# A change to a kernel

A Trainium2 kernel in raw Bass. Each change is traced through the code before it is run; then its result is given, and at the end why.

## The inputs

From the reference program:

~~~python
D_MODEL = 1024
BATCH = 1
SEQ = 256
DEPTH = 2
BRANCH_W = 512
N_BRANCH = 3
GM_GROUPS = 4
GM_GROUP_W = BRANCH_W // GM_GROUPS
GM_CHUNK = 128
RET_HEADS = 4
RET_HD = BRANCH_W // RET_HEADS
RET_CHUNK = 128
ROPE_BASE = 10000.0
GDN_HEADS = 4
GDN_HD = BRANCH_W // GDN_HEADS
GDN_CHUNK = 64
CONV_K = 3
EPS = 1e-6
IN_SPLITS = (BRANCH_W,) * 3 + (BRANCH_W,) * 4 + (BRANCH_W,) * 4 + (GDN_HEADS,) * 4
IN_COLS = sum(IN_SPLITS)
IN_OFFSETS = tuple(int(o) for o in np.cumsum(IN_SPLITS)[:-1])
F32 = jnp.float32
N_HYB = (DEPTH + 1) // 2
N_REC = DEPTH // 2
NORM_EPS = 1e-6
CONV_K_2 = 4
D_FF = 2816
D_SSM = D_MODEL
SSM_HEAD_DIM = 64
SSM_HEADS = D_SSM // SSM_HEAD_DIM
SSM_GROUPS = 2
SSM_STATE = 128
SSM_CONV_DIM = D_SSM + 2 * SSM_GROUPS * SSM_STATE
SSD_CHUNK = 128
FOX_HEAD_DIM = 128
FOX_HEADS = 8
D_FOX = FOX_HEADS * FOX_HEAD_DIM
Q_BLOCK = 128
HYB_IN = D_SSM + SSM_CONV_DIM + SSM_HEADS + 3 * D_FOX + FOX_HEADS
D_RNN = D_MODEL
RNN_BLOCKS = 8
RG_LRU_C = 8.0
def setup_inputs(seed=0):
    out = dict(first_inputs(seed))
    for name, value in second_inputs(seed + 1).items():
        if name != "x":
            out[name + "_2"] = value
    return out
def setup_inputs(seed=0):
    import zlib
    import numpy as np
    out = dict(_drawn_inputs(seed))
    spreads = {}
    factors = {'gm_ln_b': 6.426, 'rec_b_a_2': 30.761, 'rec_b_x_2': 8.0}
    for name, (base, spread) in spreads.items():
        noise = np.random.default_rng([zlib.crc32(name.encode()), seed]).standard_normal(out[name].shape)
        drawn = base * np.exp(spread * noise) if base else spread * noise
        out[name] = __import__('jax').numpy.asarray(drawn.astype(out[name].dtype))
    for name, factor in factors.items():
        out[name] = (out[name] * factor).astype(out[name].dtype)
    return out
~~~

## The kernel

This version passes the check below. Parts that the changes do not touch are left out, as marked.

~~~python
from contextlib import ExitStack
import concourse.bass as bass
from concourse import mybir
import numpy as np
F32 = mybir.dt.float32
F32R = mybir.dt.float32r
I32 = mybir.dt.int32
ALU = mybir.AluOpType
ACT = mybir.ActivationFunctionType
AX = mybir.AxisListType
P = 128
S = 256
M = S // P
D = 1024
DEPTH = 2
BW = 512
NH = 4
HD = 128
FF = 2816
EPS = 1e-6
UNIT = 2048
RAW_SLOTS = 3
SPLIT_SLOTS = 3
KD = D // P
# ... lines 25 to 31 left out
    units = [min(per, chunks - c) for c in range(0, chunks, per)]
# ... lines 33 to 180 left out
    def wait(self, name, k=1):
        self.seen[name] = self.seen.get(name, 0) + k
        self.eng.wait_ge(self.sems[name], self.seen[name])
    def sig(self, ins, name):
        ins.then_inc(self.sems[name], 1)
        self.wait(name)
    def step(self, ins):
        self.sig(ins, self.own)
# ... lines 189 to 191 left out
        self.evacs = {"evac_act": 0, "evac_dve": 0}
        self.history = []
def program(nc, x_in, weights, params, wide, token_mix, gate_mix, const, dist, out):
    NU = weights.shape[0]
    with ExitStack() as ctx:
        def sb(name, shape, dt=F32):
            return ctx.enter_context(nc.sbuf_tensor(name, shape, dt))
        SEMS = (
# ... lines 200 to 206 left out
            "ot_ready", "out_landed", "out_read", "ov_done", "params_landed", "params_used", "probs_ready",
            "probs_t", "probs_t_read", "product_sq", "qk_done", "qk_ready", "qs_done", "r_ready", "rec_out",
            "rope_done", "row_done", "rs_ready", "rv_ready", "sc_masked", "sc_ready", "small_done",
# ... lines 210 to 216 stand in the diff
        raw = sb("raw", [P, RAW_SLOTS, UNIT])
        wh = sb("wh", [P, SPLIT_SLOTS, UNIT], F32R)
# ... lines 219 to 231 left out
        pg = ctx.enter_context(nc.psum_tensor("pg", [P, 4, 512], F32))
# ... lines 233 to 240 left out
        def V(off, n=1024):
            return arena[:, off:off + n]
        def heads(ap, n=NH):
            return ap.rearrange("p (h e) -> p h e", h=n)
        def fp(name):
            return par[:, FP[name][0]:FP[name][1]]
        def spar(name):
            return par[:, SP[name][0]:SP[name][1]]
# ... lines 249 to 254 left out
        def half(i):
# ... lines 256 to 259 left out
        def times(ap, n):
            return ap.unsqueeze(1).broadcast_to([ap.shape[0], n, ap.shape[1]])
        SS, RS, SS4, SX4 = sm[:, 0:2], sm[:, 2:4], sm[:, 4:8], sm[:, 940:944]
        SB, SBH, SD, VH = sm[:, 948:950], sm[:, 950:952], sm[:, 952:954], sm[:, 954:956]
# ... lines 264 to 291 left out
        NMAX, RSUM = sm[:, 600:616], sm[:, 616:632]
# ... lines 293 to 312 left out
        FOX_Q, FOX_K, FOX_V, REC_GATE = xn[:, :], V(2048, 2048), V(4096, 2048), V(2048, 2048)
# ... lines 314 to 320 left out
        REC_BLOCKS = column_halves(REC_GATE, ACT.Gelu_apprx_tanh)
        IN_SCAN = 3 + 4 * 2 + 3
        PREPARE_AFTER_SCAN = 8 * KD - (3 + 5 + 3 + 3 + 2 + 1 + 1 + 4 + 4 + 2 * 5) - IN_SCAN - 4 - 4
        DIST, MASKS, LN_GAINS, TOKEN_MIX = spare(plainh, 8), V(12288, 2048), V(8192), V(9216, 512)
# ... lines 325 to 331 stand in the diff
            return slice(m * P, (m + 1) * P)
        block = ctx.enter_context(nc.Block())
        @block.tensor
        def _(pe):
# ... lines 336 to 342 left out
            def prepare(n):
                for _ in range(n):
# ... lines 345 to 349 left out
                    pair, slot, i = st.block % 2, st.used % SPLIT_SLOTS, k % 4
# ... lines 351 to 354 left out
                    if i == 3:
                        last.then_inc(sem["unit_used"], 1)
# ... lines 357 to 368 left out
                    groups["waited"] = need
            def products(pair, slot, w, i, ch, m, start, stop):
# ... lines 371 to 377 stand in the diff
                    for u, chs in enumerate(units):
                        if m == 0:
                            pe.wait_ge(sem["split_low"], first + u + 1)
                        for i, ch in enumerate(chs):
                            last = products(pair, (first + u) % SPLIT_SLOTS, w, i, ch, m, begin and n == 0,
                                            end and n == sum(map(len, units)) - 1)
                            n += 1
                            if m == 0 and done and n == sum(map(len, units)):
# ... lines 386 to 395 stand in the diff
                        pe.wait_ge(sem[st.history[-2][0]], st.history[-2][1])
                    pair = st.block % 2
                    last_block = tail is not None and b == len(widths) - 1
                    chs, units = chunk0, []
# ... lines 400 to 403 left out
                    plain = units[:len(units) - by_tile]
                    for u, chs in enumerate(plain):
                        slot = st.used % SPLIT_SLOTS
                        pe.wait_ge(sem["split_low"], st.used + 1)
# ... lines 408 to 431 stand in the diff
                        c.wait("x_ready")
                        tile_groups(0, dst, n - 5)
                return between
            def tile_groups(m, dst, b):
                for g in (2 * b, 2 * b + 1):
                    n = groups["made"]
                    if n - 3 > groups["waited"]:
                        pe.wait_ge(sem["tr_low"], n - 3)
                        groups["waited"] = n - 3
                    for j in range(2):
                        last = pe.transpose(ps[:, bank_of(n), j * P:(j + 1) * P],
                                            x[:, m, (2 * g + j) * P:(2 * g + j + 1) * P], ident)
                        group_of[(dst + 2 * g + j, m)] = n + 1
                    last.then_inc(sem["tr_done"], 1)
                    groups["made"] = n + 1
# ... lines 447 to 461 left out
            def transpose_split(src, chunks, dst=0, drain=True):
                transpose_groups(src, range(chunks // 2), dst)
                if drain and groups["made"] > groups["waited"]:
                    pe.wait_ge(sem["tr_low"], groups["made"])
                    groups["waited"] = groups["made"]
            def small_gemm(n):
                c.wait("small_w_low")
                for m in range(M):
                    for k in range(KD):
                        last = split_product(ps[:, m, 0:n], hTh[:, k, m * P:(m + 1) * P], hTl[:, k, m * P:(m + 1) * P],
                                             swh[:, k * n:(k + 1) * n], swl[:, k * n:(k + 1) * n], k == 0, k == KD - 1)
                last.then_inc(sem["small_done"], 1)
            def features_of_x(dst=0):
# ... lines 475 to 482 stand in the diff
                    pe.wait_ge(sem["evac_act"], st.evacs["evac_act"] - 2 + t)
                    if t == 2:
                        c.wait("conv_read")
                    src = rawp[t].rearrange("p (m d) -> p m d", m=M)
# ... lines 487 to 496 left out
                for t in range(3):
# ... lines 498 to 501 left out
                    src = cvp[t].rearrange("p (h s) -> p h s", h=NH)
# ... lines 503 to 589 left out
                for t in range(4):
# ... lines 591 to 618 left out
                    c.wait("vn_ready")
# ... lines 620 to 628 left out
            def retention():
# ... lines 630 to 640 left out
                c.wait("y_ready")
# ... lines 642 to 677 left out
            def merge_out(l):
                gemm(D, (512,) * 2, ("evac_act",) * 2)
                gmlp(l)
                gemm(D, (512,), ("evac_act",))
                c.wait("y_ready", 2)
# ... lines 683 to 705 stand in the diff
                def late():
                    pe.wait_ge(sem["evac_dve"], hidden_done)
                    transpose_groups(hid, LATE, 0)
                hidden_done = st.evacs["evac_dve"]
                gemm(FF, (512,) * 2, ("evac_dve",) * 2, between=late,
                     tail=(lambda n: None) if following is None else first_tile(following))
            def hybrid():
# ... lines 713 to 716 left out
                pe.wait_ge(sem["evac_act"], st.evacs["evac_act"])
# ... lines 718 to 789 left out
                pe.wait_ge(sem["evac_act"], st.evacs["evac_act"])
# ... lines 791 to 824 left out
                                first_tile(X_AT), 1, "tile_done")
# ... lines 826 to 829 left out
            def out_half(pair, half_, chunk0, turn):
                for u in range(2):
# ... lines 832 to 838 left out
                    last.then_inc(sem["unit_used"], 1)
                    st.used += 1
                    if turn and u == turn - 1:
                        c.wait("y_ready")
# ... lines 843 to 872 left out
            def recurrent():
                gemm(D, (512,) * 2, ("evac_act",) * 2, head=True)
                pe.wait_ge(sem["evac_act"], st.evacs["evac_act"])
# ... lines 876 to 885 left out
                pe.wait_ge(sem["mix_landed"], 16 * (DEPTH + 1))
# ... lines 887 to 895 left out
                pe.wait_ge(sem["evac_act"], st.evacs["evac_act"])
# ... lines 897 to 906 left out
                groups["made"] += 2
# ... lines 908 to 918 stand in the diff
            recurrent()
            ffn()
        @block.scalar
        def _(act):
            c = Counter(act, sem, "act_step")
            st = Stream()
            def pump(to):
                while st.split < min(to, NU):
                    u = st.split
                    slot = u % SPLIT_SLOTS
                    act.wait_ge(weight_landed[u % RAW_SLOTS], 16 * (u // RAW_SLOTS + 1))
                    if u >= SPLIT_SLOTS:
                        act.wait_ge(sem["unit_used"], u - SPLIT_SLOTS + 1)
                    act.activation(wh[:, slot, :], raw[:, u % RAW_SLOTS, :], ACT.Copy).then_inc(sem["split_high"], 1)
                    st.split += 1
            def gemm(rows_, widths, evacs, read=None):
                for i, (w, by) in enumerate(zip(widths, evacs)):
                    st.used += len(units_of(rows_, w))
                    pump(st.used + 2)
                    if by == "evac_act":
                        act.wait_ge(sem["unit_used"], st.used)
                        read(i, 2 * (st.block % 2), w).then_inc(sem["evac_act"], 1)
                    st.evacs[by] += 1
                    st.block += 1
                pump(st.used + 3)
# ... lines 944 to 947 left out
            def prepare(n):
# ... lines 949 to 952 left out
                if prepared[0] // KD > before // 2:
                    first, second, f = plan[before // 2]
                    act.wait_ge(sem["unit_used"], st.used - (prepared[0] // 4) % 2)
                    pair = 2 * (st.block % 2)
                    c.step(act.activation(first, pg[:, pair, :], f, scale=RS[:, 0:1]))
                    act.activation(second, pg[:, pair + 1, :], f, scale=RS[:, 1:2])\
                       .then_inc(sem["evac_act"], 1)
# ... lines 960 to 962 left out
            def split_groups(gs, dst, gain=None):
                for g in gs:
                    bank = bank_of(made[0])
                    made[0] += 1
                    c.wait("tr_done")
                    if gain is None:
                        last = act.activation(hTh[:, dst + 2 * g:dst + 2 * g + 2, :],
                                              ps[:, bank, :].rearrange("p (k s) -> p k s", k=2), ACT.Copy)
                    else:
                        for j in range(2):
                            k = 2 * g + j
                            last = act.activation(hTh[:, dst + k, :], ps[:, bank, j * S:(j + 1) * S], ACT.Copy,
                                                  scale=gain(k))
                    last.then_inc(sem["tr_high"], 1)
            def transpose_split(chunks, dst, gain=None):
                split_groups(range(chunks // 2), dst, gain)
            def features_of_x(gain, dst=0):
                for b in range(2):
                    c.wait("x_ready")
                    for m in range(M):
                        last = act.activation(xn[:, 0:512], x[:, m, 512 * b:512 * b + 512], ACT.Square,
                                              accum_out=SX4[:, 2 * b + m:2 * b + m + 1])
                        if 2 * b + m < 3:
                            c.step(last)
                    if b:
                        last.then_inc(sem["x_squares"], 1)
                    split_groups((2 * b, 2 * b + 1), dst, gain)
                pump(st.used + 3)
                c.wait("rs_ready")
# ... lines 992 to 998 left out
            def gdn():
# ... lines 1000 to 1086 left out
                act.activation(Lm, o_acc, ACT.Square).then_inc(sem["sq_done"], 1)
# ... lines 1088 to 1098 left out
            def merge_out():
# ... lines 1100 to 1110 left out
                gemm(BW, (512,) * 2, ("evac_dve",) * 2)
                first_used = st.evacs["evac_dve"]
                gemm(BW, (512,) * 2, ("evac_dve",) * 2)
# ... lines 1114 to 1121 stand in the diff
                    last = act.activation(V(0, 512), pg[:, pair + m, :], ACT.Square,
                                          accum_out=SS4[:, 2 * i + m:2 * i + m + 1])
                    c.sig(last, "product_sq")
# ... lines 1125 to 1137 left out
            def tile_split(m, gain, dst, b):
                for g in (2 * b, 2 * b + 1):
                    bank = bank_of(made[0])
                    made[0] += 1
                    c.wait("tr_done")
                    for j in range(2):
                        k = 2 * g + j
# ... lines 1145 to 1152 stand in the diff
                    if (m, b) != (1, 1):
# ... lines 1154 to 1176 stand in the diff
                    for b in range(2):
                        tile_split(1, gain, dst, b)
                    tile_squares(1)
                    c.wait("rs_var")
                    act.activation(RSD, RS, ACT.Sqrt).then_inc(sem["rs_sd"], 1)
# ... lines 1182 to 1190 stand in the diff
                    gemm(D, (w, w), ("evac_act", "evac_dve"),
                         lambda i, pair, w: read_pair(hid[:, :, at_:at_ + w], pair, ACT.Silu, w))
                    at_ += w
                    if j:
                        split_groups([g for g in EARLY if g // 2 == j - 1], 0)
                gemm_out(FF, lambda: split_groups(LATE, 0))
            def hybrid():
# ... lines 1198 to 1236 left out
                for h in range(9):
# ... lines 1238 to 1242 left out
                    if h < 8:
                        c.wait("logits_ready")
                        pr = fox_probs(h)
                        c.step(act.activation(pr[:, 0:P], pr[:, 0:P], ACT.Exp, bias=NMAX[:, 2 * h:2 * h + 1],
                                              accum_out=RSUM[:, 2 * h:2 * h + 1]))
                        act.activation(pr[:, P:3 * P], pr[:, P:3 * P], ACT.Exp, bias=NMAX[:, 2 * h + 1:2 * h + 2],
                                       accum_out=RSUM[:, 2 * h + 1:2 * h + 2]).then_inc(sem["probs_ready"], 1)
# ... lines 1250 to 1254 left out
                act.wait_ge(sem["evac_act"], st.evacs["evac_act"])
                act.activation(HYB_Z, HYB_Z, ACT.Silu).then_inc(sem["z_ready"], 1)
                pump(st.used + 4)
                c.wait("o_sq")
                for m in range(M):
                    for g in range(2):
                        last = act.activation(V(6144, 512),
                                              xs[:, 512 * (2 * m + g):512 * (2 * m + g) + 512], ACT.Square,
                                              accum_out=SS4[:, 2 * m + g:2 * m + g + 1])
# ... lines 1264 to 1270 left out
            def recurrent():
# ... lines 1272 to 1301 left out
                    act.activation(hTh[:, 4 * i:4 * i + 4, :], V(8192 + 1024 * i).rearrange("p (n s) -> p n s", n=4),
                                   ACT.Copy).then_inc(sem["tr_high"], 1)
# ... lines 1304 to 1318 stand in the diff
            ffn()
            act.wait_ge(sem["params_landed"], 16 * 3)
            next_x(gains(rp("g0")), X_AT)
# ... lines 1322 to 1328 left out
        def _(dve):
            c = Counter(dve, sem, "dve_step")
            st = Stream()
            tt, ts, stt = dve.tensor_tensor, dve.tensor_scalar, dve.scalar_tensor_tensor
            def pump(to):
                while st.split < min(to, NU):
                    u = st.split
                    slot = u % SPLIT_SLOTS
                    dve.wait_ge(sem["split_high"], u + 1)
                    tt(wl[:, slot, :], raw[:, u % RAW_SLOTS, :], wh[:, slot, :], ALU.subtract)\
                        .then_inc(sem["split_low"], 1)
                    st.split += 1
            def gemm(rows_, widths, evacs, read=None):
                for i, (w, by) in enumerate(zip(widths, evacs)):
                    st.used += len(units_of(rows_, w))
                    pump(st.used + 2)
                    if by == "evac_dve":
                        if read is not None:
                            dve.wait_ge(sem["unit_used"], st.used)
                            last = read(i, 2 * (st.block % 2), w)
                            if last is not None:
                                c.sig(last, "evac_dve")
                    st.evacs[by] += 1
                    st.block += 1
                pump(st.used + 3)
# ... lines 1354 to 1363 left out
            def split_groups(gs, dst, gain=None):
# ... lines 1365 to 1378 left out
            def transpose_split(chunks, dst, gain=None):
                split_groups(range(chunks // 2), dst, gain)
            def features_of_x(gain, dst=0):
                split_groups(range(KD // 2), dst, gain)
                pump(st.used + 3)
                c.wait("x_squares")
                c.step(tt(RS, SX4[:, 0:2], SX4[:, 2:4], ALU.add))
                rstd_of(RS, D, "rs_ready")
            def small_w(n, name):
                c.wait("small_w_high")
                tt(swl[:, 0:KD * n], name[:, 0:KD * n], swh[:, 0:KD * n], ALU.subtract).then_inc(sem["small_w_low"], 1)
            def rstd_of(ss, n, done="dve_step"):
                w = ss.shape[1]
                y, t, h = NEWTON[:, 0:w], NEWTON[:, 16:16 + w], NEWTON[:, 32:32 + w]
                c.step(ts(ss, ss, 1.0 / n, EPS, ALU.mult, ALU.add))
                ts(h, ss, -0.5, None, ALU.mult)
                c.step(ts(y.bitcast(I32), ss.bitcast(I32), 1, None, ALU.logical_shift_right))
                c.step(ts(y.bitcast(I32), y.bitcast(I32), -1.0, float(0x5F3759DF), ALU.mult, ALU.add))
                for i in range(3):
                    c.step(tt(t, y, y, ALU.mult))
# ... lines 1399 to 1404 stand in the diff
            ret_qk_read = [0]
            def retention_masks(l, hs):
# ... lines 1407 to 1416 left out
            def gdn(l):
# ... lines 1418 to 1420 left out
                for m in range(M):
                    src = ps[:, m, 0:16].rearrange("p (d t h) -> p d t h", d=2, t=2)
# ... lines 1423 to 1427 left out
                stt(ABS, TOT, -1.0, TOT, ALU.mult, ALU.max).then_inc(sem["gate_abs"], 1)
                w = fp("conv")
                for t in range(3):
                    c.wait("conv_tr")
                    acc = cvp[t].rearrange("p (h s) -> p h s", h=NH)
                    src = [ps[:, 2 * (t % 2) + h // 2, (h % 2) * S:(h % 2 + 1) * S] for h in range(NH)]
# ... lines 1434 to 1452 left out
                for t, dst in enumerate((qn, kn)):
# ... lines 1454 to 1458 left out
                    src = ps[:, 2 * t:2 * t + 2, :].rearrange("p m (h e) -> p (m h) e", h=NH)
# ... lines 1460 to 1547 left out
                    dve.tensor_copy(VN, ps[:, 0, :]).then_inc(sem["vn_ready"], 1)
# ... lines 1549 to 1590 left out
            def delta_result():
                dve.wait_ge(sem["evac_act"], ret_qk_read[0])
# ... lines 1593 to 1599 left out
                tt(o_acc, o_acc, DELTA_Z, ALU.mult).then_inc(sem["y_ready"], 1)
# ... lines 1601 to 1611 left out
            def retention():
# ... lines 1613 to 1640 left out
                last.then_inc(sem["y_ready"], 1)
            def gmlp_values(l):
                dve.wait_ge(sem["evac_act"], st.evacs["evac_act"])
                dve.wait_ge(sem["wide_landed"], 16 * (l + 1))
# ... lines 1645 to 1661 left out
            def gmlp():
                c.wait("mix_done")
                for m in range(M):
                    for g in range(NH):
                        o = 512 * m + g * P
# ... lines 1667 to 1673 stand in the diff
                            dve.wait_ge(sem["evac_act"], st.evacs["evac_act"])
                        g = V(2048 + 2048 * (n % 2), 2048).rearrange("p (m d) -> p m d", m=M)
                        o = slice(512 * i, 512 * i + 512)
                        dst = V(0 if n == 0 else 6144, 2048).rearrange("p (m d) -> p m d", m=M)
                        last = tt(dst[:, :, o], g[:, :, o], pg[:, pair:pair + 2, :], ALU.mult)
                        if n == 2:
                            c.sig(last, "evac_dve")
                            y = V(0, 2048).rearrange("p (m d) -> p m d", m=M)
                            tt(y[:, :, o], y[:, :, o], dst[:, :, o], ALU.add).then_inc(sem["y_ready"], 1)
# ... lines 1683 to 1692 left out
                dve.engine_nop().then_inc(sem["params_used"], 1)
                gemm(D, (512,), ("evac_act",))
                gemm(BW, (512,) * 2, ("evac_dve",) * 2, read_branch(0))
                gemm(BW, (512,) * 2, ("evac_dve",) * 2, read_branch(1))
# ... lines 1697 to 1720 stand in the diff
                        st.used += 1
                        if between and i == 0 and n == 1:
                            pump(st.used + 2)
                            between()
                    if i == 0:
                        pump(st.used + 2)
                        dve.wait_ge(sem["wide_landed"], 16 * (DEPTH + 1 + posts[0]))
                        posts[0] += 1
                        pair = 2 * (st.block % 2)
                        dve.wait_ge(sem["unit_used"], st.used)
                        for m in range(M):
                            c.wait("product_sq")
# ... lines 1733 to 1739 left out
            def tile_split(m, gain, dst, b):
                for g in (2 * b, 2 * b + 1):
                    bank = bank_of(made[0])
                    made[0] += 1
                    c.wait("tr_high")
                    for j in range(2):
                        k = 2 * g + j
# ... lines 1747 to 1757 stand in the diff
                c.step(stt(TERM[:, m:m + 1], r, r, VH[:, m:m + 1], ALU.mult, ALU.mult))
# ... lines 1759 to 1774 stand in the diff
                    pump(st.used + 3)
                    c.wait("x_squares")
                    c.step(tt(RS, SX4[:, 0:2], SX4[:, 2:4], ALU.add))
# ... lines 1778 to 1781 left out
                    c.step(tt(TERM, RECIP, RECIP, ALU.mult))
                    c.step(tt(TERM, TERM, RSH, ALU.mult))
# ... lines 1784 to 1792 stand in the diff
                    dve.wait_ge(sem["evac_act"], st.evacs["evac_act"])
                    for m in range(M):
                        last = stt(hid[:, m, at_:at_ + w], pg[:, pair + m, 0:w], RS[:, m:m + 1], hid[:, m, at_:at_ + w],
# ... lines 1796 to 1803 left out
            def hybrid():
# ... lines 1805 to 1816 left out
                stt(SEXP, SAB, -1.0, SAB, ALU.mult, ALU.max).then_inc(sem["gate_abs"], 1)
                w, b = spar("conv"), spar("conv_b")
                cv = V(3072, 3072).rearrange("p (k s) -> p k s", k=12)
                for g in range(6):
                    c.wait("conv_tr")
                    ks = (2 * g, 2 * g + 1)
                    src = {k: ps[:, g % 4, (k % 2) * S:(k % 2 + 1) * S] for k in ks}
# ... lines 1824 to 1849 left out
                dve.wait_ge(sem["back_read"], DEPTH + 1)
# ... lines 1851 to 1906 left out
                last.then_inc(sem["y_ready"], 1)
# ... lines 1908 to 1919 left out
            def recurrent():
# ... lines 1921 to 1923 left out
                for g in range(4):
                    c.wait("conv_tr")
                    ks = (2 * g, 2 * g + 1)
                    src = {k: ps[:, g, (k % 2) * S:(k % 2 + 1) * S] for k in ks}
# ... lines 1928 to 1973 left out
            dve.wait_ge(sem["x_landed"], 16)
            for b in range(2):
# ... lines 1976 to 1997 stand in the diff
            dve.engine_nop().then_inc(sem["params_used"], 1)
            ffn()
            dve.wait_ge(sem["params_landed"], 16 * 3)
# ... lines 2001 to 2008 left out
        def _(sp):
            sp.dma_start(x[:, :, :], x_in.rearrange("a (m p) d -> p (a m) d", p=P)).then_inc(sem["x_landed"], 16)
            sp.dma_start(par[:, :], params[0]).then_inc(sem["first_params_landed"], 16)
# ... lines 2012 to 2016 left out
        def _(pool):
            c = Counter(pool, sem, None)
            pool.dma_start(ident, const[:, 0:P]).then_inc(sem["ident_landed"], 16)
# ... lines 2020 to 2026 stand in the diff
                pool.dma_start(TOKEN_MIX, token_mix[l]).then_inc(sem["mix_landed"], 16)
                if l == DEPTH - 1:
                    pool.wait_ge(sem["mix_done"], DEPTH)
# ... lines 2030 to 2038 stand in the diff
                                   gate_mix.rearrange("t p n -> p t n")).then_inc(sem["mix_landed"], 16)
                    c.wait("params_used")
                    pool.dma_start(par[:, :], params[3]).then_inc(sem["params_landed"], 16)
            y = out.rearrange("a (m p) d -> p (a m) d", p=P)
            c.wait("x_ready", 2)
            pool.dma_start(y[:, 0, :], x[:, 0, :]).then_inc(sem["out_landed"], 16)
            for b in range(2):
                c.wait("x_ready")
# ... lines 2047 to 2064 left out
~~~

## The check

Each version is built for the chip and then run in the instruction-level simulator with its race detector on. The run must end, and the outputs must be finite and agree with the reference within bounds. A version can fail by a data race, a semaphore race, a deadlock, NaN or inf, wrong values, a read of memory that it has not written, or a refusal by the build. The simulator fills memory that was never written with NaN and refuses most reads of bytes that still belong to an earlier tile.

## Change 1, to the kernel above

~~~diff
--- before.py
+++ after.py
@@ -210,7 +210,7 @@
             "small_read", "small_w_high", "small_w_low", "split_high", "split_low", "sq_done", "sq_free",
             "sq_ready", "ssd_decay", "ssd_done", "ssd_mask", "state_ready", "state_scaled", "sv_done",
             "sd_ready", "sb_ready", "rs_sd", "rs_var", "tile_done", "tr_done", "tr_high", "tr_low", "u_ready", "u_sqrt", "unit_used", "uw_done", "v_ready", "vd_ready",
-            "vn_ready", "wide_landed", "ws_done", "z_ready", "x_landed", "x_ready", "x_squares", "y_ready",
+            "vn_ready", "wide_landed", "ws_done", "z_ready", "x_landed", "x_sum", "x_ready", "x_squares", "y_ready",
         )
         sem = {n: ctx.enter_context(nc.semaphore(n)) for n in SEMS}
         weight_landed = [ctx.enter_context(nc.semaphore(f"weight_landed{i}")) for i in range(RAW_SLOTS)]
@@ -325,7 +325,7 @@
         X_AT = KF - KD
         EARLY = range(X_AT // 2)
         LATE = range(X_AT // 2, KF // 2)
-        GROUPS_BEFORE_HYB = DEPTH * 14 + 15 + 8
+        GROUPS_BEFORE_HYB = DEPTH * 18 + 15 + 4
         def bank_of(n):
             return (n + (n >= GROUPS_BEFORE_HYB)) % 4
         def tile(m):
@@ -371,7 +371,7 @@
                 low_parts_of(ch, m)
                 return split_product(pg[:, 2 * pair + m, 0:w], hTh[:, ch, tile(m)], hTl[:, ch, tile(m)],
                                      wh[:, slot, i * w:(i + 1) * w], wl[:, slot, i * w:(i + 1) * w], start, stop)
-            def tile_after_tile(pair, w, units, begin, end, between, during, done=None):
+            def tile_after_tile(pair, w, units, begin, end, between, during, done=None, both=None):
                 first = st.used
                 for m in range(M):
                     n = 0
@@ -386,10 +386,13 @@
                                 last.then_inc(sem[done], 1)
                             if m == 1 and i == len(chs) - 1:
                                 last.then_inc(sem["unit_used"], 1)
-                            if m == during and between:
+                            if between and m == during:
                                 between(n)
+                            if both and m != during:
+                                both(n)
                 st.used += len(units)
-            def gemm(rows_, widths, evacs, chunk0=0, between=None, after=2, head=False, tail=None):
+            def gemm(rows_, widths, evacs, chunk0=0, between=None, after=2, head=False, tail=None,
+                     first_at=(7, 8), early=None, inside=None):
                 units_done = 0
                 for b, (w, by) in enumerate(zip(widths, evacs)):
                     if st.block >= 2:
@@ -408,24 +411,35 @@
                         for i, ch in enumerate(chs):
                             for m in range(M):
                                 last = products(pair, slot, w, i, ch, m, ch == chunk0, ch == units[-1][-1])
-                        last.then_inc(sem["unit_used"], 1)
+                            if i == len(chs) - 1:
+                                last.then_inc(sem["unit_used"], 1)
+                            if inside and units_done == inside[0] and i == inside[1]:
+                                inside[2]()
                         st.used += 1
                         units_done += 1
                         if between and units_done == after:
                             between()
                     if last_block:
-                        tile_after_tile(pair, w, units[-2:], not plain, True, tail, 1, "tile_done")
+                        tile_after_tile(pair, w, units[-2:], not plain, True, tail, 1, "tile_done", early)
                     elif by_tile:
-                        tile_after_tile(pair, w, units, True, True, second_tile(chunk0), 0)
+                        tile_after_tile(pair, w, units, True, True, second_tile(chunk0, first_at), 0)
                     st.evacs[by] += 1
                     st.history.append((by, st.evacs[by]))
                     st.block += 1
-            def second_tile(dst):
+            def second_tile(dst, first_at):
                 def between(n):
-                    if n in (7, 8):
+                    if n in first_at:
                         c.wait("x_ready")
-                        tile_groups(1, dst, n - 7)
+                        tile_groups(1, dst, 2 - len(first_at) + first_at.index(n))
                 return between
+            def first_halves(n):
+                if n in (2, 4):
+                    c.wait("x_ready")
+                    tile_groups(n // 2 - 1, 0, 0)
+            def first_tile_rest(n):
+                if n == 2:
+                    c.wait("x_ready")
+                    tile_groups(0, 0, 1)
             def first_tile(dst):
                 def between(n):
                     if n in (5, 6):
@@ -475,8 +489,8 @@
                 for b in range(2):
                     c.wait("x_ready")
                     transpose_groups(x, (2 * b, 2 * b + 1), dst)
-            def gdn():
-                gemm(D, (512,) * 3, ("evac_act",) * 3)
+            def gdn(l):
+                gemm(D, (512,) * 3, ("evac_act",) * 3, head=l > 0, first_at=(2,))
                 small_gemm(16)
                 c.wait("small_read")
                 for t in range(3):
@@ -683,23 +697,24 @@
                 transpose_split(V(0).rearrange("p (m d) -> p m d", m=M), NH, 12, drain=False)
                 transpose_split(V(1024).rearrange("p (m d) -> p m d", m=M), NH, 16, drain=False)
                 gemm(D, (512,), ("evac_act",))
+                merged = V(0, 2048).rearrange("p (m d) -> p m d", m=M)
+                def merged_half(b):
+                    def between():
+                        c.wait("y_ready")
+                        transpose_groups(merged, (2 * b, 2 * b + 1), 0)
+                    return between
                 for n in range(3):
                     if n == 2:
                         gemm(D, (512,) * 2, ("evac_act",) * 2)
-                    gemm(BW, (512,) * 2, ("evac_dve",) * 2, chunk0=16 - 4 * n)
-                merged = V(0, 2048).rearrange("p (m d) -> p m d", m=M)
-                c.wait("y_ready")
-                transpose_groups(merged, (0, 1), 0)
-                def second_half():
-                    c.wait("y_ready")
-                    transpose_groups(merged, (2, 3), 0)
-                gemm(D, (512,) * 2, ("evac_dve",) * 2, between=second_half, after=1)
-            def ffn(head=True, following=None):
-                if not head:
-                    features_of_x(X_AT)
+                    gemm(BW, (512,) * 2, ("evac_dve",) * 2, chunk0=16 - 4 * n,
+                         inside=(1, 1, merged_half(0)) if n == 2 else None)
+                last_layer = l == DEPTH - 1
+                gemm(D, (512,) * 2, ("evac_dve",) * 2, inside=(0, 2, merged_half(1)),
+                     tail=first_tile(X_AT) if last_layer else first_tile_rest, early=None if last_layer else first_halves)
+            def ffn(following=None):
                 hid = V(0, 2 * FF).rearrange("p (m f) -> p m f", m=M)
                 for j, w in enumerate(FF_WIDTHS):
-                    gemm(D, (w, w), ("evac_act", "evac_dve"), chunk0=X_AT, head=head and j == 0)
+                    gemm(D, (w, w), ("evac_act", "evac_dve"), chunk0=X_AT, head=j == 0)
                     if j:
                         pe.wait_ge(sem["evac_dve"], st.evacs["evac_dve"] - 1)
                         transpose_groups(hid, [g for g in EARLY if g // 2 == j - 1], 0)
@@ -908,11 +923,12 @@
                 gemm(D, (512,) * 2, ("evac_dve",) * 2, tail=first_tile(X_AT))
             pe.wait_ge(sem["ident_landed"], 16)
             for l in range(DEPTH):
-                features_of_x()
-                gdn()
+                if l == 0:
+                    features_of_x()
+                gdn(l)
                 retention()
                 merge_out(l)
-            ffn(head=False, following=0)
+            ffn(following=0)
             hybrid()
             ffn(following=X_AT)
             ffn(following=0)
@@ -1114,8 +1130,37 @@
                 act.wait_ge(sem["evac_dve"], first_used)
                 gemm(D, (512,) * 2, ("evac_act",) * 2, read_gates(2))
                 gemm(BW, (512,) * 2, ("evac_dve",) * 2)
-                transpose_split(KD, 0)
-                gemm(D, (512,) * 2, ("evac_dve",) * 2)
+                split_groups((0, 1), 0)
+                pump(st.used + 3)
+                split_groups((2, 3), 0)
+            def next_layer_x(gain):
+                st.used += 2
+                pump(st.used + 2)
+                for m in range(M):
+                    tile_split(m, gain, 0, 0)
+                st.used += 2
+                pump(st.used + 1)
+                st.evacs["evac_dve"] += 2
+                st.block += 2
+                tile_squares(0, True)
+                tile_split(0, gain, 0, 1)
+                pump(st.used + 2)
+                tile_split(1, gain, 0, 1)
+                pump(st.used + 3)
+                tile_squares(1, True)
+                c.wait("rs_ready")
+            def first_norm(gain, dst):
+                st.used += 2
+                pump(st.used + 2)
+                for m in range(M):
+                    c.wait("x_sum")
+                    c.sig(act.activation(V(2048, 512), x[:, m, 0:512], ACT.Square, accum_out=SS4[:, m:m + 1]),
+                          "product_sq")
+                st.used += 2
+                pump(st.used + 1)
+                st.evacs["evac_dve"] += 2
+                st.block += 2
+                next_x(gain, dst, sums=True)
             def product_squares(i, pair):
                 act.wait_ge(sem["unit_used"], st.used)
                 for m in range(M):
@@ -1145,8 +1190,9 @@
                         last = act.activation(hTh[:, dst + k, tile(m)], ps[:, bank, j * P:(j + 1) * P], ACT.Copy,
                                               scale=gain(k))
                     last.then_inc(sem["tr_high"], 1)
-            def tile_squares(m):
-                for b in range(2):
+            def tile_squares(i, by_half=False):
+                for j in range(2):
+                    m, b = (j, i) if by_half else (i, j)
                     c.wait("x_ready")
                     last = act.activation(xn[:, 0:512], x[:, m, 512 * b:512 * b + 512], ACT.Square,
                                           accum_out=SX4[:, 2 * b + m:2 * b + m + 1])
@@ -1154,23 +1200,26 @@
                         c.step(last)
                     else:
                         last.then_inc(sem["x_squares"], 1)
-            def norm_root(m):
+            def norm_root(m, sums):
                 pair = 2 * ((st.block - 1) % 2)
-                c.sig(act.activation(V(0, 512), pg[:, pair + m, :], ACT.Square, accum_out=SS4[:, 2 + m:3 + m]),
-                      "product_sq")
+                if sums:
+                    c.wait("x_sum")
+                src = x[:, m, 512:D] if sums else pg[:, pair + m, :]
+                c.sig(act.activation(V(2048, 512), src, ACT.Square, accum_out=SS4[:, 2 + m:3 + m]), "product_sq")
                 act.activation(SD[:, m:m + 1], SS4[:, 2 + m:3 + m], ACT.Sqrt, bias=SB[:, m:m + 1], scale=1.0 / D)\
                    .then_inc(sem["sd_ready"], 1)
-            def next_x(gain, dst=0):
+            def next_x(gain, dst=0, sums=False):
                 c.wait("sb_ready")
                 c.step(act.activation(JUNK, SB[:, 0:1], ACT.Sqrt))
-                c.wait("tile_done")
-                norm_root(0)
+                if not sums:
+                    c.wait("tile_done")
+                norm_root(0, sums)
                 if gain is not None:
                     tile_split(0, gain, dst, 0)
                     pump(st.used + 2)
                     tile_split(0, gain, dst, 1)
                 act.wait_ge(sem["unit_used"], st.used)
-                norm_root(1)
+                norm_root(1, sums)
                 if gain is not None:
                     pump(st.used + 3)
                     tile_squares(0)
@@ -1182,9 +1231,7 @@
                     c.wait("rs_ready")
             def gains(name):
                 return lambda k: name[:, k:k + 1]
-            def ffn(name=None):
-                if name is not None:
-                    features_of_x(gains(name), X_AT)
+            def ffn():
                 hid = V(0, 2 * FF).rearrange("p (m f) -> p m f", m=M)
                 at_ = 0
                 for j, w in enumerate(FF_WIDTHS):
@@ -1304,15 +1351,20 @@
                 made[0] += 2
                 gemm_out(D)
             for l in range(DEPTH):
-                act.wait_ge(sem["params_landed" if l else "first_params_landed"], 16 * max(l, 1))
-                features_of_x(lambda k: fp("norm_g")[:, k:k + 1])
+                if l == 0:
+                    act.wait_ge(sem["first_params_landed"], 16)
+                    features_of_x(gains(fp("norm_g")))
+                else:
+                    act.wait_ge(sem["params_landed"], 16 * l)
+                    next_layer_x(gains(fp("norm_g")))
                 small_w(16, fp("small_w"))
                 gdn()
                 retention()
                 merge_out()
             act.wait_ge(sem["params_landed"], 16 * 2)
+            first_norm(gains(spar("g0")), X_AT)
             small_w(24, spar("small_w"))
-            ffn(spar("g0"))
+            ffn()
             next_x(gains(spar("g2")))
             hybrid()
             next_x(gains(spar("g4")), X_AT)
@@ -1399,6 +1451,7 @@
                     c.step(tt(t, t, h, ALU.mult))
                     c.sig(stt(ss if i == 2 else y, t, 1.5, y, ALU.add, ALU.mult), done if i == 2 else "dve_step")
             XN = xn[:, :].rearrange("p (m d) -> p m d", m=M)
+            G = V(13824)
             def head_rstd(src, n, dst):
                 c.step(dve.tensor_reduce(dst, src.rearrange("p (k e) -> p k e", e=HD), AX.X, ALU.add))
                 rstd_of(dst, n)
@@ -1667,7 +1720,7 @@
                         last = stt(V(1024)[:, o:o + P], ps[:, m, g * P:(g + 1) * P], fp("b_s")[:, g:g + 1],
                                    MLP_U[:, o:o + P], ALU.add, ALU.mult)
                 last.then_inc(sem["y_ready"], 1)
-            def merge_out(l, last_layer):
+            def merge_out(l):
                 def read_branch(n):
                     def read(i, pair, w):
                         if i == 0:
@@ -1697,24 +1750,55 @@
                 c.step(tt(V(0, 2048), V(0, 2048), V(6144, 2048), ALU.add))
                 gemm(D, (512,) * 2, ("evac_act",) * 2)
                 gemm(BW, (512,) * 2, ("evac_dve",) * 2, read_branch(2))
-                transpose_split(KD, 0)
-                def add(i, pair, w):
-                    o = slice(512 * i, 512 * i + 512)
-                    last = tt(x[:, :, o], x[:, :, o], pg[:, pair:pair + 2, :], ALU.add)
-                    if last_layer:
-                        c.step(last)
-                        for m in range(M):
-                            k = 2 * i + m
-                            dve.tensor_tensor_reduce(V(2048 + 512 * k, 512), x[:, m, o], x[:, m, o], 1.0, 0.0, ALU.mult,
-                                                     ALU.add, SX4[:, k:k + 1])
-                        if i == 0:
-                            dve.wait_ge(sem["final_g_landed"], 16)
-                        return tt(XN[:, :, o], x[:, :, o], times(V(13824)[:, o], M), ALU.mult)
-                    c.sig(last, "x_ready")
-                    return dve.engine_nop()
-                gemm(D, (512,) * 2, ("evac_dve",) * 2, add)
+                split_groups((0, 1), 0)
+                pump(st.used + 3)
+                split_groups((2, 3), 0)
+            def add(b, m):
+                pair = 2 * ((st.block + b) % 2)
+                o = slice(512 * b, 512 * b + 512)
+                return tt(x[:, m, o], x[:, m, o], pg[:, pair + m, :], ALU.add)
+            def next_layer_x(gain):
+                st.used += 2
+                pump(st.used + 2)
+                dve.wait_ge(sem["unit_used"], st.used)
+                for m in range(M):
+                    c.sig(add(0, m), "x_ready")
+                c.sig(dve.engine_nop(), "evac_dve")
+                for m in range(M):
+                    tile_split(m, gain, 0, 0)
+                st.used += 2
+                pump(st.used + 1)
+                c.wait("tile_done")
+                c.sig(add(1, 0), "x_ready")
+                tile_split(0, gain, 0, 1)
+                pump(st.used + 2)
+                dve.wait_ge(sem["unit_used"], st.used)
+                c.sig(add(1, 1), "x_ready")
+                c.sig(dve.engine_nop(), "evac_dve")
+                tile_split(1, gain, 0, 1)
+                pump(st.used + 3)
+                st.evacs["evac_dve"] += 2
+                st.block += 2
+                c.wait("x_squares")
+                c.step(tt(RS, SX4[:, 0:2], SX4[:, 2:4], ALU.add))
+                rstd_of(RS, D, "rs_ready")
+            def first_norm(gain, dst):
+                st.used += 2
+                pump(st.used + 2)
+                dve.wait_ge(sem["unit_used"], st.used)
+                for m in range(M):
+                    c.sig(add(0, m), "x_sum")
+                c.sig(dve.engine_nop(), "evac_dve")
+                dve.wait_ge(sem["final_g_landed"], 16)
+                for m in range(M):
+                    tt(XN[:, m, 0:512], x[:, m, 0:512], G[:, 0:512], ALU.mult)
+                c.wait("product_sq", 2)
+                c.sig(ts(SB, SS4[:, 0:2], 1.0 / D, EPS, ALU.mult, ALU.add), "sb_ready")
+                c.step(ts(SBH, SB, -0.5, None, ALU.mult))
+                st.used += 2
+                pump(st.used + 1)
+                next_x(1.0, gain, dst, sums=True)
             posts = [0]
-            G = V(13824)
             def gemm_out(rows_, half, between=None):
                 for i in range(2):
                     for n in range(len(units_of(rows_, 512))):
@@ -1747,11 +1831,20 @@
                         last = stt(hTl[:, dst + k, tile(m)], ps[:, bank, j * P:(j + 1) * P], gain(k),
                                    hTh[:, dst + k, tile(m)], ALU.mult, ALU.subtract)
                     last.then_inc(sem["tr_low"], 1)
-            def tile_update(m, half):
-                pair = 2 * ((st.block - 1) % 2)
-                c.wait("product_sq")
-                stt(VH[:, m:m + 1], SS4[:, 2 + m:3 + m], -0.5 * half / D, SBH[:, m:m + 1], ALU.mult, ALU.add)
-                c.sig(tt(XN[:, m, 512:D], pg[:, pair + m, :], G[:, 512:D], ALU.mult), "evac_dve" if m else "dve_step")
+            def tile_update(m, half, sums):
+                if sums:
+                    c.sig(add(1, m), "x_sum")
+                    if m:
+                        c.sig(dve.engine_nop(), "evac_dve")
+                    c.step(tt(XN[:, m, 512:D], x[:, m, 512:D], G[:, 512:D], ALU.mult))
+                    c.wait("product_sq")
+                    stt(VH[:, m:m + 1], SS4[:, 2 + m:3 + m], -0.5 * half / D, SBH[:, m:m + 1], ALU.mult, ALU.add)
+                else:
+                    pair = 2 * ((st.block - 1) % 2)
+                    c.wait("product_sq")
+                    stt(VH[:, m:m + 1], SS4[:, 2 + m:3 + m], -0.5 * half / D, SBH[:, m:m + 1], ALU.mult, ALU.add)
+                    c.sig(tt(XN[:, m, 512:D], pg[:, pair + m, :], G[:, 512:D], ALU.mult),
+                          "evac_dve" if m else "dve_step")
                 c.wait("sd_ready")
                 r = RECIP[:, m:m + 1]
                 c.step(dve.reciprocal(r, SD[:, m:m + 1]))
@@ -1759,16 +1852,22 @@
                 c.step(stt(SS[:, m:m + 1], TERM[:, m:m + 1], 1.5 * half, r, ALU.add, ALU.mult))
                 for b in range(2):
                     o = slice(512 * b, 512 * b + 512)
-                    c.sig(stt(x[:, m, o], XN[:, m, o], SS[:, m:m + 1], x[:, m, o], ALU.mult, ALU.add), "x_ready")
-            def next_x(half, gain=None, dst=0):
+                    if sums:
+                        c.sig(ts(x[:, m, o], XN[:, m, o], SS[:, m:m + 1], None, ALU.mult), "x_ready")
+                    else:
+                        c.sig(stt(x[:, m, o], XN[:, m, o], SS[:, m:m + 1], x[:, m, o], ALU.mult, ALU.add), "x_ready")
+            def next_x(half, gain=None, dst=0, sums=False):
                 c.wait("tile_done")
-                tile_update(0, half)
+                tile_update(0, half, sums)
                 if gain is not None:
                     tile_split(0, gain, dst, 0)
                     pump(st.used + 2)
                     tile_split(0, gain, dst, 1)
                 dve.wait_ge(sem["unit_used"], st.used)
-                tile_update(1, half)
+                tile_update(1, half, sums)
+                if sums:
+                    st.evacs["evac_dve"] += 2
+                    st.block += 2
                 if gain is not None:
                     for b in range(2):
                         tile_split(1, gain, dst, b)
@@ -1784,9 +1883,7 @@
                     c.sig(stt(RS, TERM, 1.5, RECIP, ALU.add, ALU.mult), "rs_ready")
             def gains(name):
                 return lambda k: name[:, k:k + 1]
-            def ffn(name=None):
-                if name is not None:
-                    features_of_x(gains(name), X_AT)
+            def ffn():
                 hid = V(0, 2 * FF).rearrange("p (m f) -> p m f", m=M)
                 at_ = 0
                 def read(i, pair, w):
@@ -1976,22 +2073,20 @@
                 dve.engine_nop().then_inc(sem["x_ready"], 1)
                 c.wait("x_ready")
             for l in range(DEPTH):
-                dve.wait_ge(sem["params_landed" if l else "first_params_landed"], 16 * max(l, 1))
-                features_of_x(lambda k: fp("norm_g")[:, k:k + 1])
+                if l == 0:
+                    dve.wait_ge(sem["first_params_landed"], 16)
+                    features_of_x(gains(fp("norm_g")))
+                else:
+                    dve.wait_ge(sem["params_landed"], 16 * l)
+                    next_layer_x(gains(fp("norm_g")))
                 small_w(16, fp("small_w"))
                 gdn(l)
                 retention()
-                merge_out(l, l == DEPTH - 1)
-            c.step(tt(SS, SX4[:, 0:2], SX4[:, 2:4], ALU.add))
-            rstd_of(SS, D)
-            for b in range(2):
-                o = slice(512 * b, 512 * b + 512)
-                for m in range(M):
-                    last = ts(x[:, m, o], XN[:, m, o], SS[:, m:m + 1], None, ALU.mult)
-                c.sig(last, "x_ready")
+                merge_out(l)
             dve.wait_ge(sem["params_landed"], 16 * 2)
+            first_norm(gains(spar("g0")), X_AT)
             small_w(24, spar("small_w"))
-            ffn(spar("g0"))
+            ffn()
             next_x(0.5, gains(spar("g2")))
             hybrid()
             next_x(1.0, gains(spar("g4")), X_AT)
@@ -2020,7 +2115,7 @@
             pool.wait_ge(weight_landed[RAW_SLOTS - 1], 16)
             pool.dma_start(cst[:, P:], const[:, P:]).then_inc(sem["const_landed"], 16)
             for l in range(DEPTH):
-                pool.wait_ge(sem["x_ready"], 2 * (l + 1))
+                pool.wait_ge(sem["x_ready"], 2 + 4 * l)
                 pool.dma_start(DIST, dist).then_inc(sem["dist_landed"], 16)
                 c.wait("o_ready", 4)
                 pool.dma_start(LN_GAINS, wide[7 + l]).then_inc(sem["wide_landed"], 16)
@@ -2030,9 +2125,9 @@
                     pool.dma_start(V(13824), wide[6]).then_inc(sem["final_g_landed"], 16)
                 c.wait("params_used")
                 pool.dma_start(par[:, :], params[l + 1]).then_inc(sem["params_landed"], 16)
-            c.wait("x_ready", 2 * DEPTH)
+            c.wait("x_ready", 2 + 4 * (DEPTH - 1))
             for i in range(6):
-                c.wait("x_ready", 4 if i else 2)
+                c.wait("x_ready", 4)
                 pool.dma_start(V(13824), wide[i]).then_inc(sem["wide_landed"], 16)
                 if i == 2:
                     pool.dma_start(V(11776, 2048).rearrange("p (t n) -> p t n", t=2),
~~~

### Trace

1. Hunks in order.
 - `SEMS` gains `x_sum`.
 - `GROUPS_BEFORE_HYB` goes from 28+15+8 = 51 to 36+15+4 = 55 (ps banks).
 - `tile_after_tile` gains `both`, called in the pass `m != during`.
 - `gemm` gains `first_at`, `early`, `inside`. `second_tile` is generalised; `first_halves` and `first_tile_rest` are new (ps, `x_ready`).
 - PE `gdn(l)` uses a head gemm for l > 0.
 - PE `merge_out` moves merged transposes into `inside` and gives the last gemm a tail (hTh/hTl chunks 0..7, or X_AT..). `ffn` loses `features_of_x`.
 - ACT: `next_layer_x`, `first_norm`, `tile_squares(i, by_half)`, `norm_root(m, sums)` with scratch V(2048,512).
 - DVE: `add`, `next_layer_x`, `first_norm`, `tile_update(..., sums)`. `G` moves up.
 - Main loops call these; the final norm block goes.
 - Pool thresholds on `x_ready` become 2+4l, then 6, then steps of 4.

2. Pool counts. The initial loop gives `x_ready` 2. `next_layer_x` at l=1 gives 4 (two `add(0,m)`, two `add(1,m)`), total 6. `first_norm` uses `x_sum` for sums and four `x_ready` in `tile_update`, total 10. Pool waits 2, then 2+4=6, then `c.wait("x_ready", 2 + 4*(DEPTH-1))` = 6, then 10 before overwriting V(13824). All reads of `G` in `first_norm` precede the last x write on DVE, which itself waited for them through `c.step`. These counts agree.

3. Group numbering. Layer 0 makes 4 + 6 + 4 = 14 groups (0..13). `next_layer_x` makes 8 (14..21), layer 1 makes 10 (22..31), the first norm 8 (32..39), hid 11 (40..50), the following x 8 (51..58). Hybrid therefore starts at 59, yet the constant is 55. Does the jump at 55 break bank reuse? Group 55 takes bank 0, last used by group 52, while the ring wait asks only `tr_low` ≥ 52. Group 55 is tile 1's first, issued by `second_tile` at n=7; by then chunk 6 of tile 0 was multiplied behind `low_parts_of`, whose group entry is 54+1 = 55. So 52, 53 and 54 are drained. Group 59 gets (59+1)%4 = 0, the same residue as 51 had before. The odd constant is harmless.

4. `inside=(1, 1, merged_half(0))`. Let the two BW units be U and U+1. PE finishes unit U and signals it, then stops in unit U+1 after i=1 on `y_ready`. DVE, at i=0, pumps to U+3, waits `unit_used` U+1 and runs `read_branch(2)`, which signals `y_ready`. ACT's split of U+2 needs `unit_used` ≥ U, so no cycle arises. The target chunks 0..3 of hTh were last read by the gate gemm, earlier on PE; the running gemm reads chunk0=16-8=8 upward. Matmuls complete in program order, so `tr_done` covers those reads. That part holds.

5. `inside=(0, 2, merged_half(1))`: after chunk 2 of block 0, chunks 4..7 are transposed. Groups 12 and 13 need `tr_low` ≥ 9 and 10, which is already met. Chunks 4..7 are needed only in the next unit. Merged features thus occupy hTh/hTl chunks 0..7, both tiles, at `dst` 0, as `split_groups((0, 1), 0)` and `split_groups((2, 3), 0)` confirm.

6. Now the last block of that gemm in layer 0, with `tail=first_tile_rest, early=first_halves`. `chunk0` defaults to 0, so the block reads chunks 0..7 through `hTh[:, ch, tile(m)]`. The loop is `for m in range(M)` outside, chunks inside. `during` is 1, so `both` runs in pass m=0.
 - m=0, chunks 0 and 1: merged data, right.
 - n=2: `c.wait("x_ready")`, `tile_groups(0, 0, 0)`: groups 14 and 15, from `x[:, 0, 0:512]`, recorded as `group_of[(0..3, 0)]`.
 - m=0, chunk 2: which data lies in `hTh[:, 2, tile(0)]`?

7. Who writes those bytes? ACT `next_layer_x` runs `tile_split(m, gain, 0, 0)`, whose line is `hTh[:, dst + k, tile(m)]` with dst 0, k = 0..3. DVE writes `hTl[:, dst + k, tile(m)]` likewise. These are exactly the merged chunks that PE has yet to read: chunks 2 and 3 of tile 0, and after n=4 (`tile_groups(1, 0, 0)`) chunks 0..3 of tile 1, which pass m=1 reads in full. No other copy of merged exists in hTh; V(0,2048) is not an operand of this gemm.

8. Is this a race or an ordered overwrite? `products` begins with `low_parts_of(ch, m)`. Its body is partly left out, but `group_of` is overwritten with the new numbers: chunk 2 of tile 0 now names group 15+1 = 16, and the printed tail sets `groups["waited"] = need`. With such a wait PE stands until `tr_low` ≥ 16, that is, until ACT and DVE have both finished writing the new x features, and then multiplies them. Earlier PE reads precede `tr_done`. So the overwrite is ordered and the wrong operand is read on every schedule. Were the omitted lines to skip the wait, the same access would be unordered.

9. Does a hang come first? ACT before `tile_split`: st.used becomes U+4, `pump(U+6)` splits unit U+5, which needs `unit_used` ≥ U+3, done in block 0. DVE waits `unit_used` U+4, met when block 0 ends, then adds half 0 and signals `x_ready` twice. PE gets groups 14 and 15 drained, runs to n=4, makes groups 16 and 17, continues with `split_low` U+6, and increments `tile_done`. DVE then does `add(1,0)`; PE at m=1, n=2 takes that `x_ready` and makes chunks 4..7 of tile 0, already consumed. ACT `tile_squares(0, True)` takes two `x_ready`, and `pump(st.used + 2)` = U+8 needs `unit_used` U+5, reached midway in pass 1. No cycle.

10. Size of the damage. For output columns 512..1023 of layer 0, tile 0 contracts 2 of 8 chunks with normalised-input-style x features (scaled by `gain`, still without rstd) in place of merged values, and tile 1 contracts 4 of 8. All values are finite and written. The result goes into x and through every later layer.

11. Last layer. `first_tile(X_AT)` targets chunks from KF-KD = 14 upward, outside the merged 0..7, so no such overlap exists there. `first_norm`: `x_sum` increments are two from `add(0,m)` and two in `tile_update`; ACT waits two, then one in each `norm_root`. The scratch V(2048,512) overlays gates of n=2, read by DVE before the merged features. ACT writes it after `x_sum`, which follows on DVE. It closes.

12. New operands: `add` has one PSUM input and writes SBUF; the ScalarE Square reads SBUF or PSUM. Both fit the Trainium skill's PSUM page, which allows at most one PSUM tensor input for a VectorE instruction.

13. Weighing: the bank constant, semaphore counts and hang candidates close. The overlap of step 7 stands and is met in the first layer on every schedule. The order given by `group_of` makes it a wrong result, with a data race as the lesser possibility owing to the omitted lines. The forecast is finite, wrong output.

Verdict before the run: it gives wrong values (chance of passing: 6 in 100).

### Result

The version failed with a data race.

~~~text
PsumBankConflict: PSUM bank conflict (core 0): Activation READ(pg) and the earlier PE WRITE(pg) both use PSUM bank 2, partitions 0-31, and nothing orders them: the earlier instruction is PE instruction #4756 and engine Activation is only synchronized with PE instructions through #4738.
Prior Instruction I-5198 :  PE Matmult out=[dt.float32@pg_set+1024:[[2048, 128], [1, 512]]] in=[dt.float32r@wh_set+2560:[[6144, 128], [1, 512]], dt.float32r@hTl_set+4864:[[5632, 128], [1, 128]]] start_tensor_calc=False stop_tensor_calc=False tile_size=(128, 128) tile_position=(0, 0) 
Current Instruction I-10707 : ACT Activation wait:S[tile_done]>=1 out=[dt.float32@arena_set+2048:[[14848, 128], [1, 512]], dt.float32@sm_set+6:[[968, 128], [1, 1]]] in=[dt.float32@pg_set+1024:[[2048, 128], [1, 512]], 0, 1, 0] func=ActivationFunctionType.Square  update:S[product_sq]++1
~~~

## Trying a fix

The activation reads `pg` bank 2 behind `tile_done` >= 1, while PE's #4756 writes it. The reader is `norm_root(0, sums)` without sums. PE now raises `tile_done` once in each merge gemm, but ACT's `next_layer_x` never waits for it and `if not sums:` skips it in `next_x`. DVE waits both times. The first ffn's increment is therefore the third, and ACT, two behind, passes on layer 0's. ACT must count both; a wait at each twin of DVE's keeps later ones aligned too. Steps 6 to 8 found a second fault: x features overwrite merged chunks still to be read. Layer 0 needs another home: chunks 12 to 19, whose readers `chunk0=16 - 4 * n` have finished. Layer 1 keeps 0 to 7, clear of `X_AT`, 14.

~~~diff
--- before.py
+++ after.py
@@ -324,4 +324,5 @@
         DIST, MASKS, LN_GAINS, TOKEN_MIX = spare(plainh, 8), V(12288, 2048), V(8192), V(9216, 512)
         X_AT = KF - KD
+        MERGED_AT = (12,) * (DEPTH - 1) + (0,)
         EARLY = range(X_AT // 2)
         LATE = range(X_AT // 2, KF // 2)
@@ -702,5 +703,5 @@
                     def between():
                         c.wait("y_ready")
-                        transpose_groups(merged, (2 * b, 2 * b + 1), 0)
+                        transpose_groups(merged, (2 * b, 2 * b + 1), MERGED_AT[l])
                     return between
                 for n in range(3):
@@ -710,5 +711,5 @@
                          inside=(1, 1, merged_half(0)) if n == 2 else None)
                 last_layer = l == DEPTH - 1
-                gemm(D, (512,) * 2, ("evac_dve",) * 2, inside=(0, 2, merged_half(1)),
+                gemm(D, (512,) * 2, ("evac_dve",) * 2, chunk0=MERGED_AT[l], inside=(0, 2, merged_half(1)),
                      tail=first_tile(X_AT) if last_layer else first_tile_rest, early=None if last_layer else first_halves)
             def ffn(following=None):
@@ -1113,5 +1114,5 @@
                 transpose_split(NH, 8, lambda k: fp("gdn_g"))
                 prepare(4)
-            def merge_out():
+            def merge_out(l):
                 def read_gates(n, first=0):
                     def read(i, pair, w):
@@ -1131,7 +1132,7 @@
                 gemm(D, (512,) * 2, ("evac_act",) * 2, read_gates(2))
                 gemm(BW, (512,) * 2, ("evac_dve",) * 2)
-                split_groups((0, 1), 0)
+                split_groups((0, 1), MERGED_AT[l])
                 pump(st.used + 3)
-                split_groups((2, 3), 0)
+                split_groups((2, 3), MERGED_AT[l])
             def next_layer_x(gain):
                 st.used += 2
@@ -1144,4 +1145,5 @@
                 st.block += 2
                 tile_squares(0, True)
+                c.wait("tile_done")
                 tile_split(0, gain, 0, 1)
                 pump(st.used + 2)
@@ -1212,6 +1214,5 @@
                 c.wait("sb_ready")
                 c.step(act.activation(JUNK, SB[:, 0:1], ACT.Sqrt))
-                if not sums:
-                    c.wait("tile_done")
+                c.wait("tile_done")
                 norm_root(0, sums)
                 if gain is not None:
@@ -1361,5 +1362,5 @@
                 gdn()
                 retention()
-                merge_out()
+                merge_out(l)
             act.wait_ge(sem["params_landed"], 16 * 2)
             first_norm(gains(spar("g0")), X_AT)
@@ -1751,7 +1752,7 @@
                 gemm(D, (512,) * 2, ("evac_act",) * 2)
                 gemm(BW, (512,) * 2, ("evac_dve",) * 2, read_branch(2))
-                split_groups((0, 1), 0)
+                split_groups((0, 1), MERGED_AT[l])
                 pump(st.used + 3)
-                split_groups((2, 3), 0)
+                split_groups((2, 3), MERGED_AT[l])
             def add(b, m):
                 pair = 2 * ((st.block + b) % 2)
~~~

ACT's first unsummed wait becomes 3, the current gemm's own increment. Neither new wait can hang: what follows each already depends on DVE's `add(1, 0)`, which stands behind `tile_done`. Layer 0's merged features keep their bytes, and layer 1's `DIST` load waits for `x_ready` 6, raised after the last read. The risk lies in left-out lines that may use chunks 12 to 19 or track groups differently, and in a further fault that the early stop hid. Passing is likelier than not. Chance of passing: 72 in 100.

The patched version passed the check.

The patched version passed the check and was not run on a chip. The patch cures the race by restoring ACT's count, and gives up no overlap of the change. The pass shows that the new home of layer 0's merged features works. It does not prove the overwrite, since no run tested those hunks alone. That chunks 12 to 19 are otherwise free rests partly on left-out lines.

## Why change 1 failed

A wait through `Counter.wait` means "this increment" only while the engine has counted every earlier one. Before the change the merge gemms had no `tail` and raised no `tile_done`; the first increment was the first feed-forward's, and each `next_x` waited once. This comes from the code and the message. A chip would be harmed: by the code ACT may square an unfinished sum, and the Trainium skill's PSUM page says a TensorE write and a ScalarE read of one bank and quadrant at the same time raise `PSUM_COLLISION`.

The second fault follows from the code alone. A semaphore that orders a write after earlier reads does not keep the old data for later reads: an operand may be replaced only after its last read. Before the change `features_of_x` was issued after the whole merge gemm, so all its products stood ahead of the new transposes in PE's program order. `first_halves` runs while products of the merge gemm are still to come, so the chunks that it has rewritten must not be among those that PE has yet to read. Chunks whose last read has passed may be reused, as `first_tile_rest` does with chunks 4 to 7 of tile 0.

The trace in hindsight. Step 9 mentions that PE "increments `tile_done`" and follows only DVE's wait; step 11 counts `x_sum` alone. Step 13 then states that "semaphore counts" close. It was assumed that each engine's private count kept pace. Listing increments against waits for ACT as well as DVE would have shown the gap.

Steps 6 to 8 found a separate fault that the code supports. The patched version mends it too, but no run compared values while that fault was present, so its wrong values are inferred from the code. The run does not contradict step 8. Step 13's forecast of finite, wrong output, with a data race only as the lesser possibility, named the wrong failure: the bank conflict was reported, and at a different place from the overlap of step 7.

To carry over. When a change adds increments to a semaphore that several engines follow through private cumulative counts, tally increments against waits for each engine separately, including engines whose new path does not need the wait. A skipped wait can let a later one pass on an old increment.
